# A change to a kernel

A Trainium2 kernel in Tile. Each change is traced through the code before it is run; then its result is given, and at the end why.

## The inputs

From the reference program:

~~~python
D_MODEL = 1024
BATCH = 1
SEQ = 1024
DEPTH = 1
N_META = 16
BLOCK = 128
PAD = BLOCK - N_META
WINDOW = 128
A_HEADS = 8
A_KV_HEADS = 2
A_HEAD_DIM = 64
B_HEADS = 8
B_HEAD_DIM = 64
B_Q_RANK = 256
B_KV_RANK = 128
IDX_HEADS = 4
IDX_DIM = 64
TOPK_MAX = 256
N_BUCKETS = 32
MAX_DISTANCE = 128
TOTAL_HEADS = A_HEADS + B_HEADS
D_FF = -(-8 * D_MODEL // (3 * 256)) * 256
EPS = 1e-6
NEG = -1e30
IN_WIDTHS = (A_HEADS * A_HEAD_DIM, A_KV_HEADS * A_HEAD_DIM, A_KV_HEADS * A_HEAD_DIM,
             B_Q_RANK, B_KV_RANK, IDX_HEADS * IDX_DIM, IDX_DIM, IDX_HEADS, 2 * D_MODEL)
IN_SPLITS = tuple(sum(IN_WIDTHS[:i + 1]) for i in range(len(IN_WIDTHS) - 1))
D_IN = sum(IN_WIDTHS)
kernel_name = "hybrid_gated_swa_sink_dsa_mla_block"
_drawn_inputs = setup_inputs
def setup_inputs(seed: int = 0) -> dict:
    key = jax.random.key(seed)
    ks = jax.random.split(key, 24)
    f32 = jnp.float32
    def dense(k, shape, fan_in):
        return jax.random.normal(k, shape, f32) * (fan_in ** -0.5)
    def gain(k, shape):
        return 1.0 + 0.05 * jax.random.normal(k, shape, f32)
    return {
        "x": jax.random.normal(ks[0], (BATCH, SEQ, D_MODEL), f32),
        "meta_tokens": jax.random.normal(ks[1], (N_META, D_MODEL), f32),
        "attn_norm_g": gain(ks[2], (DEPTH, D_MODEL)),
        "w_in": dense(ks[3], (DEPTH, D_MODEL, D_IN), D_MODEL),
        "b_gates": 0.02 * jax.random.normal(ks[4], (DEPTH, 2 * D_MODEL), f32),
        "q_norm_g": gain(ks[5], (DEPTH, B_Q_RANK)),
        "kv_norm_g": gain(ks[6], (DEPTH, B_KV_RANK)),
        "w_uq": dense(ks[7], (DEPTH, B_Q_RANK, B_HEADS * B_HEAD_DIM), B_Q_RANK),
        "w_uk": dense(ks[8], (DEPTH, B_KV_RANK, B_HEADS, B_HEAD_DIM), B_KV_RANK),
        "w_uv": dense(ks[9], (DEPTH, B_KV_RANK, B_HEADS, B_HEAD_DIM), B_KV_RANK),
        "idx_k_ln_g": gain(ks[10], (DEPTH, IDX_DIM)),
        "idx_k_ln_b": 0.02 * jax.random.normal(ks[11], (DEPTH, IDX_DIM), f32),
        "sinks": 0.5 * jax.random.normal(ks[12], (DEPTH, A_HEADS), f32),
        "rel_bias": 0.2 * jax.random.normal(ks[13], (N_BUCKETS, TOTAL_HEADS), f32),
        "w_branch_a": dense(ks[14], (DEPTH, A_HEADS * A_HEAD_DIM, D_MODEL), A_HEADS * A_HEAD_DIM),
        "w_branch_b": dense(ks[15], (DEPTH, B_HEADS * B_HEAD_DIM, D_MODEL), B_HEADS * B_HEAD_DIM),
        "w_out": dense(ks[16], (DEPTH, D_MODEL, D_MODEL), D_MODEL),
        "ffn_norm_g": gain(ks[17], (DEPTH, D_MODEL)),
        "w_ffn_gate": dense(ks[18], (DEPTH, D_MODEL, D_FF), D_MODEL),
        "w_ffn_up": dense(ks[19], (DEPTH, D_MODEL, D_FF), D_MODEL),
        "w_ffn_down": dense(ks[20], (DEPTH, D_FF, D_MODEL), D_FF),
        "final_norm_g": gain(ks[21], (D_MODEL,)),
    }
def setup_inputs(seed=0):
    import zlib
    import numpy as np
    out = dict(_drawn_inputs(seed))
    spreads = {}
    factors = {'attn_norm_g': 3.31,
     'b_gates': 8.0,
     'q_norm_g': 8.0,
     'kv_norm_g': 7.14,
     'idx_k_ln_g': 5.895,
     'idx_k_ln_b': 8.0,
     'sinks': 64.0,
     'rel_bias': 2.898,
     'ffn_norm_g': 6.502}
    for name, (base, spread) in spreads.items():
        noise = np.random.default_rng([zlib.crc32(name.encode()), seed]).standard_normal(out[name].shape)
        drawn = base * np.exp(spread * noise) if base else spread * noise
        out[name] = jnp.asarray(drawn.astype(out[name].dtype))
    for name, factor in factors.items():
        out[name] = (out[name] * factor).astype(out[name].dtype)
    return out
~~~

## The kernel

This version passes the check below. Parts that the changes do not touch are left out, as marked.

~~~python
from contextlib import ExitStack
import numpy as np
import concourse.bass as bass
from concourse import mybir
from concourse.masks import make_identity
F32 = mybir.dt.float32
F32R = mybir.dt.float32r
BF = mybir.dt.bfloat16
I32 = mybir.dt.int32
AF = mybir.ActivationFunctionType
ALU = mybir.AluOpType
AX = mybir.AxisListType
PSUM = bass.MemoryType.PSUM
DRAM = bass.MemoryType.DRAM
P = 128
D = 1024
KC = D // P
T = 1024
NB = T // P
NM = 16
C = NM + T
# ... lines 22 to 26 left out
EPS = 1e-6
NBUCK = 32
NT = 383
UNIT = 1024
# ... lines 31 to 33 left out
def width(j):
    return NM + P * (j + 1)
def pieces(n):
# ... lines 37 to 39 left out
        out.append(step)
        n -= step
    out.append(n)
    out = out[::-1]
    res, at = [], 0
    for s in out:
# ... lines 46 to 66 stand in the diff
        nc = self.nc
        if scale is None:
            nc.scalar.copy(hi, ps)
        else:
            nc.scalar.activation(hi, ps, AF.Copy, scale=scale)
        if lo_pool:
            nc.gpsimd.tensor_sub(lo, ps, hi.bitcast(F32))
        elif scale is None:
            nc.vector.tensor_sub(lo, ps, hi.bitcast(F32))
        else:
            nc.vector.scalar_tensor_tensor(lo, ps, scale, hi.bitcast(F32), op0=ALU.mult, op1=ALU.subtract)
    def spread(self, ps, hi, lo, scale):
        nc = self.nc
        hv = hi.rearrange("p (m e) q -> p m e q", e=2)
        lv = lo.rearrange("p (m e) q -> p m e q", e=2)
# ... lines 82 to 117 stand in the diff
        return out
    def mm3(self, ps, terms, start=True, stop=True):
        nc = self.nc
        n = len(terms)
        for i, (lh, ll, rh, rl) in enumerate(terms):
            nc.tensor.matmul(ps, lh, rh, start=start and i == 0, stop=False)
            nc.tensor.matmul(ps, lh, rl, start=False, stop=False)
            nc.tensor.matmul(ps, ll, rh, start=False, stop=stop and i == n - 1)
    def rsqrt(self, pool, v, n, tag):
        nc = self.nc
        y = pool.tile([P, n], F32, name=f"{tag}_y", tag=f"{tag}_y", bufs=1)
        a = pool.tile([P, n], F32, name=f"{tag}_a", tag=f"{tag}_a", bufs=1)
        yi = y.bitcast(I32)
        nc.vector.tensor_scalar(yi, v.bitcast(I32), 1, None, op0=ALU.logical_shift_right)
        nc.vector.tensor_scalar(yi, yi, -1.0, float(0x5F3759DF), op0=ALU.mult, op1=ALU.add)
        for _ in range(3):
            nc.vector.tensor_mul(a, y, y)
            nc.vector.scalar_tensor_tensor(a, a, -0.5, v, op0=ALU.mult, op1=ALU.mult)
            nc.vector.scalar_tensor_tensor(y, a, 1.5, y, op0=ALU.add, op1=ALU.mult)
        return y
    def run(self):
        self.phase1()
        self.phase_b()
        self.phase_mix()
        self.phase_ffn()
    def setup(self, tmp):
        nc, I, const = self.nc, self.I, self.const
# ... lines 145 to 151 left out
        self.zero = const.tile([P, 1], F32, name="zero")
        nc.vector.memset(self.zero, 0.0)
        raw = tmp.tile([rows, P], F32, name="vraw")
        at = 0
# ... lines 156 to 160 left out
        for k, name in enumerate(("idx_k_ln_g", "idx_k_ln_b")):
            for o in range(2):
                nc.scalar.dma_start(ln[k:k + 1, 64 * o:64 * o + 64], I[name])
        nc.scalar.dma_start(self.sink, I["sinks"].to_broadcast([P, 8]))
        pt = self.tp.tile([P, 512], F32, name="tp", tag="tp")
        nc.tensor.transpose(pt[:, :rows], raw, self.ident[:rows, :rows])
        nc.vector.tensor_copy(self.vec, pt[:, :rows])
        pt = self.tp.tile([P, 512], F32, name="tp", tag="tp")
# ... lines 169 to 171 left out
        nc.vector.tensor_scalar(self.vec[:, g:g + 16], self.vec[:, g:g + 16], 0.5, None, op0=ALU.mult)
        g = self.col["q_norm_g"]
        nc.vector.tensor_scalar(self.vec[:, g:g + 2], self.vec[:, g:g + 2], 0.125, None, op0=ALU.mult)
    def bias_tables(self, tmp):
        nc, I = self.nc, self.I
        self.bias_dram = [self.dr.tile([P, 8, NT], F32, name=f"bias_dram{k}") for k in range(2)]
        hot = tmp.tile([NBUCK, 2, NT], F32, name="hot")
# ... lines 179 to 196 stand in the diff
        self.nc.sync.dma_start(dst, skew)
    def phase1(self):
        nc, I = self.nc, self.I
        self.bqkv_dram = self.dr.tile([P, NB + 1, 384], F32, name="bqkv_dram")
        self.gate_dram = self.dr.tile([16, P, T], F32, name="gate_dram")
        self.oa_dram = self.dr.tile([P, 4, T], F32, name="oa_dram")
# ... lines 203 to 212 stand in the diff
            self.scores = [None] + [scp.tile([P, width(j)], F32, name=f"score{j}") for j in range(1, NB)]
# ... lines 214 to 232 stand in the diff
        self.xtiles = {}
        for b in (0, 1, 2, 3, NB, 4, 5, 6, 7):
            n = NM if b == NB else P
            t = self.xtiles[b] = xp.tile([n, D], F32, name=f"x{b}")
            nc.sync.dma_start(t, I["meta_tokens"] if b == NB else I["x"][0][P * b:P * b + P, :])
    def norm_x(self, xp):
        nc, I = self.nc, self.I
        gcol = self.col["attn_norm_g"]
        tiles = self.xtiles
        st = [xp.tile([P, 5], F32, name=f"ss{h}") for h in range(2)]
# ... lines 243 to 245 left out
        for half in range(2):
            blocks = list(range(4 * half, 4 * half + 4)) + ([NB] if half == 0 else [])
            ss = st[half]
# ... lines 249 to 256 left out
            for k in range(KC):
                pt = self.tp.tile([P, 512], F32, name="tp", tag="tp")
                for i in range(4):
                    nc.tensor.transpose(pt[:, P * i:P * i + P], tiles[4 * half + i][:, P * k:P * k + P], self.ident)
                cols = slice(NM + 512 * half, NM + 512 * half + 512)
                self.split(pt, self.xt_hi[:, k, cols], self.xt_lo[:, k, cols], scale=self.vec[:, gcol + k:gcol + k + 1])
            if half == 0:
                pt = self.tp.tile([P, 512], F32, name="tp", tag="tp")
                for k in range(KC):
                    nc.tensor.transpose(pt[:, NM * k:NM * k + NM], tiles[NB][:, P * k:P * k + P], self.ident[:NM, :NM])
                mv = xp.tile([P, KC, NM], F32, name="mv")
                nc.vector.tensor_mul(mv, pt[:, :P].rearrange("p (k t) -> p k t", k=KC),
                                     self.vec[:, gcol:gcol + KC].unsqueeze(2).to_broadcast([P, KC, NM]))
                self.split(mv, self.xt_hi[:, :, :NM], self.xt_lo[:, :, :NM])
    def tok(self, b):
        return slice(0, NM) if b == NB else slice(NM + P * b, NM + P * b + P)
    def x_terms(self, b, w, wcols):
        c = self.tok(b)
        return [(self.xt_hi[:, k, c], self.xt_lo[:, k, c], w[k][0][:, wcols], w[k][1][:, wcols]) for k in range(KC)]
    def win(self, lo, n):
# ... lines 277 to 283 stand in the diff
        iq = ip.tile([P, NB, 256], F32, name="iq")
        for b in [NB] + list(range(NB)):
            n = NM if b == NB else P
            ps = self.mm.tile([P, 512], F32, name="ps", tag="ps")
            lo = 68 if b == NB else 0
            self.mm3(ps[:n, lo:324], self.x_terms(b, w, slice(lo, 324)))
# ... lines 290 to 292 left out
            nc.vector.tensor_scalar(iw[:, b, :], ps[:, 320:324], 1.0 / 16, None, op0=ALU.mult)
            if b == 0:
                continue
            nc.scalar.copy(iq[:, b, :], ps[:, :256])
        NBP = NB + 1
        mu = ip.tile([P, NBP], F32, name="mu")
# ... lines 299 to 305 stand in the diff
        nc.vector.tensor_scalar(var, var, 1.0 / 64, EPS, op0=ALU.mult, op1=ALU.add)
        r = self.rsqrt(ip, var, NBP, "rk")
        ikd = ip.tile([P, NBP, 2, 64], F32, name="ikd")
# ... lines 309 to 315 stand in the diff
            for i, b in enumerate(bs):
                nc.tensor.transpose(pt[:, n * i:n * i + n], ikd[:n, b].rearrange("p o d -> p (o d)"), self.ident[:n, :n])
            c = slice(self.tok(bs[0]).start, self.tok(bs[-1]).stop)
            nc.vector.tensor_scalar(val[:, c], pt[:, :n * len(bs)], self.lnT[:, 0:1], self.lnT[:, 1:2], op0=ALU.mult, op1=ALU.add)
            nc.scalar.copy(ikT[:, c], val[:, c])
# ... lines 321 to 327 stand in the diff
                nc.tensor.transpose(pt[:, P * h:P * h + P], dup[:, h].rearrange("p o d -> p (o d)"), self.ident)
            iqt = [ip.tile([P, 4, P], F32R, name=nm, tag=nm, bufs=2) for nm in ("iqh", "iql")]
            self.split(pt.rearrange("p (h q) -> p h q", h=4), *iqt)
            for h in range(4):
                r = ip.tile([P, C], F32, name="relu", tag="relu", bufs=2)
                for at, n in pieces(W):
                    ps = self.sp.tile([P, 512], F32, name="s", tag="s")
                    nc.tensor.matmul(ps[:, :n], iqt[0][:, h, :], ikT[:, at:at + n], start=True, stop=False)
                    nc.tensor.matmul(ps[:, :n], iqt[1][:, h, :], ikT[:, at:at + n], start=False, stop=True)
                    nc.scalar.activation(r[:, at:at + n], ps[:, :n], AF.Relu)
                wcol = iw[:, j, h:h + 1]
                s = self.scores[j]
                if h == 0:
                    nc.vector.tensor_scalar(s, r[:, :W], wcol, None, op0=ALU.mult)
                else:
                    nc.vector.scalar_tensor_tensor(s, r[:, :W], wcol, s, op0=ALU.mult, op1=ALU.add)
            self.causal(self.scores[j][:, W - P:], P, 0, LOW)
    def causal(self, ap, n, off, fill):
        self.nc.gpsimd.affine_select(out=ap, in_=ap, pattern=[[-1, n]], compare_op=ALU.is_ge, fill=fill, base=off, channel_multiplier=1)
    def window_masks(self):
        b = self.bt_a
        g = self.nc.gpsimd
        g.affine_select(out=b, in_=b, pattern=[[0, 8], [-1, 256]], compare_op=ALU.is_ge, fill=NEG, base=P, channel_multiplier=1)
        g.affine_select(out=b, in_=b, pattern=[[0, 8], [1, 256]], compare_op=ALU.is_gt, fill=NEG, base=0, channel_multiplier=-1)
# ... lines 352 to 400 stand in the diff
                for m in range(2):
                    self.feature_cols(ps[:, m, :], wq, slice(P * m, P * m + P), NM + 256 * u, 256)
                self.spread(ps, qhi, qlo[0], 0.125)
                for b in range(2 * u, 2 * u + 2):
                    self.window_block(ap, g, b, (qhi, qlo[0]), ka[g])
    def window_block(self, ap, g, b, q, ka):
        nc = self.nc
        qc = slice(P * (b % 2), P * (b % 2) + P)
        W = 144 if b == 0 else 256
        k0 = NM + P * (b - 1) if b else 0
        pr = ap.tile([P, 4, 256], F32, name="pa", tag="pa", bufs=2)
        mx = ap.tile([P, 4], F32, name="mxa", tag="mxa", bufs=2)
        for hp in range(2):
            ps = self.sp.tile([P, 512], F32, name="s", tag="s")
# ... lines 415 to 422 stand in the diff
        es = ap.tile([P, 4], F32, name="esa", tag="esa", bufs=2)
        nm = ap.tile([P, 4], F32, name="nma", tag="nma", bufs=2)
        su = ap.tile([P, 4], F32, name="sua", tag="sua", bufs=2)
        nc.vector.tensor_scalar(nm, mx, -1.0, None, op0=ALU.mult)
        nc.vector.tensor_add(es, self.sink[:, 4 * g:4 * g + 4], nm)
        nc.scalar.activation(es, es, AF.Exp)
        for h in range(4):
            nc.scalar.activation(pr[:, h, :W], pr[:, h, :W], AF.Exp, bias=nm[:, h:h + 1], accum_out=su[:, h:h + 1])
        nc.vector.tensor_add(su, su, es)
        nc.vector.reciprocal(su, su)
        for h in range(4):
            nc.gpsimd.tensor_scalar(pr[:, h, :W], pr[:, h, :W], su[:, h:h + 1], 1.0, op0=ALU.mult, op1=ALU.mult)
        acc = self.pv.tile([P, 512], F32, name="pv", tag="pv")
        tiles = [(NB, 0, NM), (0, NM, P)] if b == 0 else [(b - 1, 0, P), (b, P, P)]
        for i, (blk, at, n) in enumerate(tiles):
            pt = self.tp.tile([P, 512], F32, name="tp", tag="tp")
# ... lines 439 to 451 left out
    def merge_heads(self, pool, acc, o):
        nc = self.nc
        _, nh, nq = acc.shape
# ... lines 455 to 460 left out
    def select_topk(self, ap):
# ... lines 462 to 476 left out
        def count(js, op, at=None):
            for j in js:
                junk = ap.tile([P, C], BF, name="cj", tag="cj", bufs=1)
                nc.vector.tensor_scalar(junk[:, :width(j)], self.scores[j], (thr if at is None else at)[:, j - 1:j], None,
                                        op0=op, op1=ALU.add, accum_out=cnt[:, j - 1:j])
        def signs(js):
            for j in js:
                junk = ap.tile([P, C], BF, name="sj", tag="sj", bufs=1)
                nc.scalar.activation(junk[:, :width(j)], self.scores[j], AF.Sign, bias=thr[:, j - 1:j], scale=-1.0,
                                     accum_out=cnt[:, j - 1:j])
# ... lines 487 to 500 left out
        def flush(ap_):
            a_ = aux[:, :ap_.shape[1]]
            nc.vector.scalar_tensor_tensor(a_, ap_, -1.0, ap_, op0=ALU.mult, op1=ALU.max)
            nc.vector.scalar_tensor_tensor(ap_, a_, 1.1754944e-38, ap_, op0=ALU.is_ge, op1=ALU.mult)
        flush(thr)
        up = ap.tile([P, n], F32, name="up")
        nc.vector.scalar_tensor_tensor(up, thr, -1.0, thr, op0=ALU.mult, op1=ALU.max)
        nc.vector.scalar_tensor_tensor(up, up, 1.2 * 2.0 ** -24, thr, op0=ALU.mult, op1=ALU.add)
# ... lines 509 to 513 left out
        nc.vector.scalar_tensor_tensor(ua, ca, float(TOPK), ua, op0=ALU.is_ge, op1=ALU.mult)
        nc.vector.tensor_add(ta, ta, ua)
        count(range(1, NB), ALU.is_gt)
        nc.vector.tensor_scalar(cnt, cnt, -1.0, float(TOPK), op0=ALU.mult, op1=ALU.add)
        for j in range(1, NB):
# ... lines 519 to 526 stand in the diff
            nc.vector.scalar_tensor_tensor(eq[:, :W], s, t, eq[:, :W], op0=ALU.is_gt, op1=ALU.add)
            nc.vector.tensor_scalar(self.mask[j], eq[:, :W], -1.0, -NEG, op0=ALU.add, op1=ALU.mult)
            self.causal(self.mask[j][:, W - P:], P, 0, NEG)
    def gates(self):
# ... lines 531 to 555 stand in the diff
        self.clear(self.vm.rearrange("p h d -> p (h d)"))
        self.kvp = self.b_es.enter_context(self.pool("kv"))
        self.kv0 = self.keys_values(self.kvp, 0)
# ... lines 559 to 568 stand in the diff
            qlo = [wp.tile([P, 4, 256], F32R, name=f"qlo{k}") for k in range(2)]
            for t in qlo:
                self.clear_lo(t)
            self.unit = 0
            for g in range(2):
                kb, vb = self.keys_values(self.kvp, 1) if g else self.kv0
                for sb in range(4):
                    self.sparse_block(wp, g, sb, kb, vb, pm, qlo[sb % 2])
        self.b_es.close()
        self.mask_es.close()
    def latents(self, bp, lp):
        nc = self.nc
        qn = [bp.tile([P, 2, T], F32R, name=f"qn{k}") for k in range(2)]
        ck = [bp.tile([P, C], F32R, name=f"ck{k}") for k in range(2)]
        gq, gk = self.col["q_norm_g"], self.col["kv_norm_g"]
        for bs in ([NB], [0, 1, 2, 3], [4, 5, 6, 7]):
            n = NM if bs[0] == NB else P
            raw = lp.tile([P, 4, 384], F32, name="braw", tag="braw", bufs=2)
            nc.sync.dma_start(raw[:n, :len(bs), :], self.bqkv_dram[:n, bs[0]:bs[-1] + 1, :])
            for c in range(3):
                if n == NM and c < 2:
                    continue
                pt = self.tp.tile([P, 512], F32, name="tp", tag="tp")
                for i, b in enumerate(bs):
                    nc.tensor.transpose(pt[:, n * i:n * i + n], raw[:n, i, P * c:P * c + P], self.ident[:n, :n])
                if c < 2:
                    cols = slice(P * bs[0], P * bs[-1] + P)
                    self.split(pt, qn[0][:, c, cols], qn[1][:, c, cols], scale=self.vec[:, gq + c:gq + c + 1])
                else:
                    cols = slice(self.tok(bs[0]).start, self.tok(bs[-1]).stop)
                    self.split(pt[:, :n * len(bs)], ck[0][:, cols], ck[1][:, cols], scale=self.vec[:, gk:gk + 1])
        return qn, ck
    def keys_values(self, bp, g):
        nc = self.nc
        ck, wuk, wuv = self.lat[1], self.wuk, self.wuv
        kb = bp.tile([P, 4, C], F32R, name="kb", tag="kb")
        vb = bp.tile([P, NB, 4, 2, 64], F32R, name="vb", tag="vb")
        for m in range(2):
            wc = slice(256 * g + P * m, 256 * g + P * m + P)
            at = 0
            for n in SPL:
# ... lines 610 to 616 stand in the diff
            ps = self.mm.tile([P, 2, 256], F32, name="ps", tag="ps")
            n = NM if b == NB else P
            for i in range(1 if b == NB else 2):
                c = self.tok(b + i)
                self.mm3(ps[:n, i, :], [(ck[0][:, c], ck[1][:, c], wuv[0][0][:, wc], wuv[0][1][:, wc])])
            if b == NB:
                vm = self.vm.rearrange("p (m e) (o d) -> p m e o d", e=2, o=2)
                src = ps[:NM, 0, :].rearrange("p (m e d) -> p m e d", e=2, d=64)
                for e in range(2):
                    t = bp.tile([NM, 2, 2, 64], F32R, name=f"vt{e}", tag=f"vt{e}", bufs=1)
                    self.split(src[:, :, e, :], t[:, :, 0, :], t[:, :, 1, :])
                    nc.scalar.copy(vm[32 * e:32 * e + NM, :, e], t.bitcast(F32))
            else:
                src = ps.rearrange("p b (h d) -> p b h d", h=4)
                self.split(src, vb[:, b:b + 2, :, 0, :], vb[:, b:b + 2, :, 1, :])
        return kb, vb
    def sparse_block(self, wp, g, sb, kb, vb, pm, qlo):
        nc = self.nc
        qn, wuq = self.lat[0], self.wuq
        col = 256 * sb
        qhi = wp.tile([P, 4, 256], F32R, name="qhi", tag="qhi", bufs=2)
        ps = self.mm.tile([P, 2, 256], F32, name="ps", tag="ps")
        for m in range(2):
            wc = slice(256 * g + P * m, 256 * g + P * m + P)
            self.mm3(ps[:, m, :], [(wuq[k][0][:, wc], wuq[k][1][:, wc], qn[0][:, k, col:col + 256], qn[1][:, k, col:col + 256])
# ... lines 642 to 644 left out
        for par in range(2):
            j = 2 * sb + par
            nw = min(256, width(j))
            t = wp.tile([P, 4, 256], F32, name=f"near{par}", tag=f"near{par}", bufs=1)
            nc.gpsimd.tensor_add(t[:, :, :nw], self.bt_b[:, 4 * g:4 * g + 4, 256 - nw:],
                                 self.mask[j][:, width(j) - nw:].unsqueeze(1).to_broadcast([P, 4, nw]))
            near.append(t)
        for pair in range(2):
            pmq = wp.tile([P, 2, 64], F32, name="pmq", tag="pmq", bufs=2)
            nc.gpsimd.memset(pmq, 0.0)
# ... lines 655 to 661 stand in the diff
    def softmax_row(self, wp, j, q, h, qc, kb, near, p, pmq):
        nc = self.nc
        W = width(j)
        nw = min(256, W)
        st = wp.tile([P, 4], F32, name="st", tag="st", bufs=6)
        init = LOW
        for at, n in pieces(W):
            ps = self.sp.tile([P, 512], F32, name="s", tag="s")
            for k in range(2):
                nc.tensor.matmul(ps[:, :n], q[k][:, h, qc:qc + P], kb[:, h, at:at + n], start=k == 0, stop=k == 1)
            cut = max(at, min(at + n, W - nw))
            for lo, hi in ((at, cut), (cut, at + n)):
                if lo == hi:
                    continue
                in1 = near[:, h, lo - (W - nw):hi - (W - nw)] if lo >= W - nw else self.mask[j][:, lo:hi]
                nc.vector.tensor_tensor_reduce(out=p[:, lo:hi], in0=ps[:, lo - at:hi - at], in1=in1, scale=1.0, scalar=init,
# ... lines 678 to 682 left out
        for dst, src in ((pmq, p[:, :NM]), (p[:, NM:W], p[:, NM:W])):
            nc.gpsimd.tensor_scalar(dst, src, st[:, 3:4], 1.0, op0=ALU.mult, op1=ALU.mult)
    def weighted_values(self, bp2, g, sb, pair, prs, pmq, vb, pm):
# ... lines 686 to 688 left out
        acc = self.pv.tile([P, 2, 256], F32, name="pv", tag="pv")
        pt = self.tp.tile([P, 512], F32, name="tp", tag="tp")
        for par in range(2):
            nc.tensor.transpose(pt[:64, P * par:P * par + P], pmq[:, par, :], self.ident)
        self.split(pt[:64, :256], pmt[0][:64], pmt[1][:64])
        for e in range(2):
            h = 2 * pair + e
            for r in range(0, 2 * sb + 2, 2):
                last = r == 2 * sb
                pt = self.tp.tile([P, 512], F32, name="tp", tag="tp")
                slots = [(r, 0), (r, 1), (r + 1, 1)] if last else [(r, 0), (r, 1), (r + 1, 0), (r + 1, 1)]
                for i, (rr, par) in enumerate(slots):
                    nc.tensor.transpose(pt[:, P * i:P * i + P], prs[par, e][:, NM + P * rr:NM + P * rr + P], self.ident)
                n = P * len(slots)
                t = [bp2.tile([P, 512], F32R, name=nm, tag=nm, bufs=3) for nm in ("pth", "ptl")]
                self.split(pt[:, :n], t[0][:, :n], t[1][:, :n])
# ... lines 705 to 711 left out
            for k in range(2):
                nc.tensor.matmul(acc[:, e, :], self.vm[:, h, :], pmt[k], start=False, stop=k == 1)
        o = bp2.tile([P, 1, 256], F32, name="o", tag="o", bufs=2)
        self.merge_heads(bp2, acc, o)
        self.split(o[:, 0, :], *[t[:, 2 * g + pair, 256 * sb:256 * sb + 256] for t in self.ob], lo_pool=True)
# ... lines 717 to 722 stand in the diff
            with self.pool("mixw", side="right") as op:
                oa = [op.tile([P, 4, T], F32R, name=f"oa{k}") for k in range(2)]
                for c in range(4):
                    raw = op.tile([P, T], F32, name="oraw", tag="oraw", bufs=1)
                    nc.sync.dma_start(raw, self.oa_dram[:, c, :])
                    self.split(raw, oa[0][:, c, :], oa[1][:, c, :], lo_pool=True)
                o = [oa, self.ob]
                for m in range(KC):
                    if m % 2 == 0:
                        w = [self.weights(wp, I[nm][0][:, P * m:P * m + 256].rearrange("(k p) n -> p k n", p=P))
                             for nm in ("w_branch_a", "w_branch_b")]
                    mc = slice(P * (m % 2), P * (m % 2) + P)
                    for half in range(2):
                        hc = slice(512 * half, 512 * half + 512)
                        s = []
                        for br in range(2):
                            gt = op.tile([P, 512], F32, name=f"g{br}", tag=f"g{br}", bufs=2)
                            nc.sync.dma_start(gt, self.gate_dram[8 * br + m, :, hc])
                            ps = self.mm.tile([P, 512], F32, name="ps", tag="ps")
# ... lines 742 to 757 left out
                        ps = self.mm.tile([P, 512], F32, name="ps", tag="ps")
# ... lines 759 to 761 left out
    def row_scale(self, pool, blocks, tag):
        nc = self.nc
        n = len(blocks)
        ss = pool.tile([P, n], F32, name=f"{tag}_ss", tag=f"{tag}_ss")
# ... lines 766 to 770 left out
    def phase_ffn(self):
        nc, I = self.nc, self.I
# ... lines 773 to 775 left out
        with self.pool("fw") as wp:
            for half in range(2):
# ... lines 778 to 783 left out
                for k in range(KC):
                    pt = self.tp.tile([P, 512], F32, name="tp", tag="tp")
                    for i in range(4):
                        nc.tensor.transpose(pt[:, P * i:P * i + P], xs[i][:, P * k:P * k + P], self.ident)
                    cols = slice(512 * half, 512 * half + 512)
# ... lines 789 to 791 left out
            for f0 in range(0, NF, G):
# ... lines 793 to 796 left out
                for i, half in order:
                    hc = slice(512 * half, 512 * half + 512)
                    pg, pu = [self.mm.tile([P, 512], F32, name="ps", tag="ps") for _ in range(2)]
                    for ps, w in zip((pg, pu), ws[i]):
                        self.mm3(ps, [(w[k][0], w[k][1], hn[0][:, k, hc], hn[1][:, k, hc]) for k in range(KC)])
                    sg = wp.tile([P, 512], F32, name="sg", tag="sg", bufs=2)
                    nc.scalar.activation(sg, pg, AF.Silu)
                    nc.vector.tensor_mul(sg, sg, pu)
                    self.split(sg, act[0][:, i, hc], act[1][:, i, hc])
                wd = self.weights(w2, I["w_ffn_down"][0][P * f0:P * (f0 + G), :].rearrange("(k p) n -> p k n", p=P))
                for b in range(NB):
                    bc = slice(P * b, P * b + P)
                    for nh in range(2):
                        nc_ = slice(512 * nh, 512 * nh + 512)
                        ps = self.sp.tile([P, 512], F32, name="s", tag="s")
                        self.mm3(ps, [(act[0][:, i, bc], act[1][:, i, bc], wd[i][0][:, nc_], wd[i][1][:, nc_]) for i in range(G)])
                        h = self.h1[:, b, nc_]
                        nc.vector.tensor_add(h, ps, h)
                    if f0 + G == NF:
                        r = self.row_scale(wp, [b], f"rf{b % 2}")
                        y = wp.tile([P, D], F32, name="y", tag=f"xs{b % 2}", bufs=1)
# ... lines 818 to 823 stand in the diff
def bucket_onehot():
    d = np.maximum(255 - np.arange(NT), 0)
    half = NBUCK // 2
    large = half + (np.log(np.maximum(d, 1).astype(np.float32) / half) / np.float32(np.log(128 / half)) * (NBUCK - half)).astype(np.int32)
    b = np.where(d < half, d, np.minimum(large, NBUCK - 1))
    hot = np.zeros((NBUCK, 2, NT), np.float32)
    hot[b, :, np.arange(NT)] = 1.0
    hot[NBUCK - 1, 1, :] -= 1.0
    return hot
def kernel(**inputs):
# ... lines 834 to 839 left out
    I = {k: nc.dram_tensor(f"in_{k}", a.shape, mybir.dt.from_np(a.dtype), kind="ExternalInput").ap() for k, a in arrays.items()}
# ... lines 841 to 845 left out
~~~

## The check

Each version is built for the chip and then run in the instruction-level simulator with its race detector on. The run must end, and the outputs must be finite and agree with the reference within bounds. A version can fail by a data race, a semaphore race, a deadlock, NaN or inf, wrong values, a read of memory that it has not written, or a refusal by the build. The simulator fills memory that was never written with NaN and refuses most reads of bytes that still belong to an earlier tile. Tile gives a tile its slot at its first write; tiles of one tag take their slots in the order in which the code first writes them, while other ready work may be reordered; a deadlock over slots is found when the kernel is built.

## Change 1, to the kernel above

~~~diff
--- before.py
+++ after.py
@@ -46,21 +46,22 @@
         res.append((at, s))
         at += s
     return res
-def block_kernel(tc, nc, I, out, dbg=None):
-    dbg = dbg or {}
+def block_kernel(tc, nc, I, out):
     es = ExitStack()
     with es:
-        mm = es.enter_context(tc.tile_pool(name="mm", bufs=3, space=PSUM))
-        sp = es.enter_context(tc.tile_pool(name="sp", bufs=2, space=PSUM))
-        tp = es.enter_context(tc.tile_pool(name="tp", bufs=2, space=PSUM))
-        pv = es.enter_context(tc.tile_pool(name="pv", bufs=1, space=PSUM))
         dr = es.enter_context(tc.tile_pool(name="dr", bufs=1, space=DRAM))
         const = es.enter_context(tc.tile_pool(name="const", bufs=1))
-        Program(tc, nc, I, out, dbg, mm, sp, tp, pv, dr, const).run()
+        Program(tc, nc, I, out, dr, const).run()
 class Program:
-    def __init__(self, tc, nc, I, out, dbg, mm, sp, tp, pv, dr, const):
-        self.tc, self.nc, self.I, self.out, self.dbg = tc, nc, I, out, dbg
-        self.mm, self.sp, self.tp, self.pv, self.dr, self.const = mm, sp, tp, pv, dr, const
+    def __init__(self, tc, nc, I, out, dr, const):
+        self.tc, self.nc, self.I, self.out, self.dr, self.const = tc, nc, I, out, dr, const
+        self.ps_es = ExitStack()
+    def psum(self, mm, sp, tp, pv):
+        self.ps_es.close()
+        for name, n in (("mm", mm), ("sp", sp), ("tp", tp), ("pv", pv)):
+            if n:
+                pool = self.ps_es.enter_context(self.tc.tile_pool(name=name, bufs=n, space=PSUM, reuse_waits="tile"))
+                setattr(self, name, pool)
     def pool(self, name, bufs=1, side=None):
         return self.tc.tile_pool(name=name, bufs=bufs, side=side, reuse_waits="tile")
     def split(self, ps, hi, lo, scale=None, lo_pool=False):
@@ -82,36 +83,40 @@
         for e in range(2):
             own, other = slice(64 * e, 64 * e + 64), slice(64 - 64 * e, 128 - 64 * e)
             nc.scalar.activation(hv[own, :, e, :], ps[own], AF.Copy, scale=scale)
-            nc.vector.scalar_tensor_tensor(lv[own, :, e, :], ps[own], scale, hv[own, :, e, :].bitcast(F32),
+            nc.vector.scalar_tensor_tensor(lv[:64, :, e, :], ps[own], scale, hv[own, :, e, :].bitcast(F32),
                                            op0=ALU.mult, op1=ALU.subtract)
             nc.gpsimd.tensor_scalar(hv[other, :, e, :], hv[own, :, e, :].bitcast(F32), 1.0, 1.0, op0=ALU.mult, op1=ALU.mult)
     def clear(self, ap):
         self.nc.gpsimd.tensor_copy(ap, self.zero.to_broadcast([P, ap.shape[1]]))
     def clear_lo(self, lo):
-        lv = lo.rearrange("p (m e) q -> p m e q", e=2)
-        for e in range(2):
-            other = slice(64 - 64 * e, 128 - 64 * e)
-            for m in range(lv.shape[1]):
-                self.nc.gpsimd.tensor_copy(lv[other, m, e, :], self.zero[other].to_broadcast([64, lv.shape[3]]))
-    def stack(self, ps, own, hi_at, dst):
-        nc = self.nc
-        h, l = slice(64 * hi_at, 64 * hi_at + 64), slice(64 - 64 * hi_at, 128 - 64 * hi_at)
-        nc.scalar.copy(dst[h], ps[own])
-        nc.vector.tensor_sub(dst[l], ps[own], dst[h].bitcast(F32))
-    def weights(self, pool, src, tag="w", bufs=None, raw_pool=None):
-        nc = self.nc
-        p, kc, n = src.shape
-        per = min(kc, max(1, UNIT // n))
+        v = lo.rearrange("p h q -> p (h q)")[64:]
+        self.nc.gpsimd.tensor_copy(v, self.zero[64:].to_broadcast([64, v.shape[1]]))
+    def stack(self, ps, own, dst):
+        nc = self.nc
+        if own.start == 0:
+            nc.scalar.copy(dst[:64], ps[own])
+            nc.vector.tensor_sub(dst[64:], ps[own], dst[:64].bitcast(F32))
+        else:
+            nc.scalar.copy(dst[64:], ps[own])
+            nc.gpsimd.tensor_scalar(dst[:64], dst[64:].bitcast(F32), 1.0, 1.0, op0=ALU.mult, op1=ALU.mult)
+            nc.vector.tensor_sub(dst[64:], ps[own], dst[64:].bitcast(F32))
+    def weights(self, pool, src, tag="w", unit=UNIT, raw_bufs=2, bufs=None):
+        nc = self.nc
+        srcs = src if isinstance(src, list) else [src]
+        p, kc = srcs[0].shape[:2]
+        n = sum(a.shape[2] for a in srcs)
+        per = min(kc, max(1, unit // n))
         out = []
         for k0 in range(0, kc, per):
             kn = min(per, kc - k0)
             t = []
-            for nm, dt in (("raw", F32), ("hi", F32R), ("lo", F32R)):
-                pl, tg, bf = (raw_pool or pool, "w", 2) if nm == "raw" else (pool, tag, bufs)
-                size = UNIT if tg == "w" else per * n
-                tl = pl.tile([p, size], dt, name=f"{tg}_{nm}", tag=f"{tg}_{nm}", bufs=bf)
+            for nm, dt, bf in (("raw", F32, raw_bufs), ("hi", F32R, bufs), ("lo", F32R, bufs)):
+                tl = pool.tile([p, unit], dt, name=f"{tag}_{nm}", tag=f"{tag}_{nm}", bufs=bf)
                 t.append(tl[:, :kn * n].rearrange("p (k n) -> p k n", k=kn))
-            nc.sync.dma_start(t[0], src[:, k0:k0 + kn, :])
+            at = 0
+            for a in srcs:
+                nc.sync.dma_start(t[0][:, :, at:at + a.shape[2]], a[:, k0:k0 + kn, :])
+                at += a.shape[2]
             nc.scalar.copy(t[1], t[0])
             nc.gpsimd.tensor_sub(t[2], t[0], t[1].bitcast(F32))
             out += [(t[1][:, k, :], t[2][:, k, :]) for k in range(kn)]
@@ -179,18 +184,12 @@
         nc.scalar.dma_start(hot, I["c_hot"])
         rb = tmp.tile([NBUCK, 16], F32, name="rb")
         nc.scalar.dma_start(rb, I["rel_bias"])
-        rbb = tmp.tile([NBUCK, 16, P], F32, name="rbb")
-        nc.vector.tensor_copy(rbb, rb.unsqueeze(2).to_broadcast([NBUCK, 16, P]))
         for k in range(2):
-            tv = tmp.tile([P, 8, NT], F32, name="tv", tag="tv")
-            for h in range(8):
-                ps = self.mm.tile([P, 512], F32, name="ps", tag="ps")
-                nc.tensor.matmul(ps[:, :NT], rbb[:, 8 * k + h, :], hot[:, k, :], start=True, stop=True)
-                if h % 2:
-                    nc.scalar.copy(tv[:, h, :], ps[:, :NT])
-                else:
-                    nc.vector.tensor_copy(tv[:, h, :], ps[:, :NT])
-            nc.sync.dma_start(self.bias_dram[k], tv)
+            ps = self.sp.tile([P, 512], F32, name="s", tag="s")
+            nc.tensor.matmul(ps[:8, :NT], rb[:, 8 * k:8 * k + 8], hot[:, k, :], start=True, stop=True)
+            tv = tmp.tile([8, NT], F32, name="tv", tag="tv", bufs=2)
+            nc.vector.tensor_copy(tv, ps[:8, :NT])
+            nc.scalar.dma_start(self.bias_dram[k].rearrange("p h n -> h p n"), tv.unsqueeze(1).to_broadcast([8, P, NT]))
     def load_bias(self, dst, k):
         src = self.bias_dram[k][:, :, :]
         skew = bass.AP(tensor=src.tensor, offset=src.offset + 127, ap=[[8 * NT - 1, P], [NT, 8], [1, 256]])
@@ -203,10 +202,10 @@
         self.mask_es = ExitStack()
         maskp = self.mask_es.enter_context(self.pool("mask"))
         self.mask = [maskp.tile([P, width(j)], BF, name=f"mask{j}") for j in range(NB)]
+        self.psum(3, 2, 2, 1)
         self.xt_es = ExitStack()
         xtp = self.xt_es.enter_context(self.pool("xt", side="right"))
-        self.wp = self.xt_es.enter_context(self.pool("w1", bufs=4, side="right"))
-        self.gp = self.xt_es.enter_context(self.pool("gt", bufs=2, side="right"))
+        self.wp = self.xt_es.enter_context(self.pool("w1", side="right"))
         self.xt_hi = xtp.tile([P, KC, C], F32R, name="xt_hi")
         self.xt_lo = xtp.tile([P, KC, C], F32R, name="xt_lo")
         with self.pool("scores") as scp:
@@ -214,19 +213,19 @@
             with self.pool("x") as xp, self.pool("setup") as tmp:
                 self.load_x(xp)
                 self.setup(tmp)
+                self.bias_tables(tmp)
                 self.norm_x(xp)
-                self.bias_tables(tmp)
-            with self.pool("bta") as bta:
-                with self.pool("idx") as ip:
-                    self.indexer(ip)
+            with self.pool("idx") as ip:
+                self.indexer(ip)
+            with self.pool("topk") as tk:
                 with self.pool("swa") as ap:
-                    self.bt_a = bta.tile([P, 8, 256], F32, name="bt_a")
+                    self.bt_a = ap.tile([P, 8, 256], F32, name="bt_a")
                     self.load_bias(self.bt_a, 0)
                     self.window_masks()
                     self.proj_tokens(ap)
                     self.window_attention(ap)
-                    self.select_topk(ap)
                     self.gates()
+                self.select_topk(tk)
         self.after_gates()
     def load_x(self, xp):
         nc, I = self.nc, self.I
@@ -277,7 +276,7 @@
         return self.I["w_in"][0][:, lo:lo + n].rearrange("(k p) n -> p k n", p=P)
     def indexer(self, ip):
         nc, I = self.nc, self.I
-        w = self.weights(self.wp, self.win(1152, 324))
+        w = self.weights(ip, self.win(1152, 324), unit=648, bufs=4)
         ik = ip.tile([P, NB + 1, 64], F32, name="ik")
         nc.gpsimd.memset(ik[:, NB, :], 0.0)
         iw = ip.tile([P, NB, 4], F32, name="iw")
@@ -299,7 +298,7 @@
         nc.vector.tensor_reduce(mu, ik, axis=AX.X, op=ALU.add)
         nc.vector.tensor_scalar(mu, mu, 1.0 / 64, None, op0=ALU.mult)
         nc.vector.tensor_sub(ik, ik, mu.unsqueeze(2).to_broadcast([P, NBP, 64]))
-        sq = ip.tile([P, NBP, 64], F32, name="sq")
+        sq = ip.tile([P, NBP, 64], F32, name="sq", tag="relu", bufs=2)
         nc.vector.tensor_mul(sq, ik, ik)
         var = ip.tile([P, NBP], F32, name="var")
         nc.vector.tensor_reduce(var, sq, axis=AX.X, op=ALU.add)
@@ -309,7 +308,7 @@
         for o in range(2):
             nc.vector.tensor_mul(ikd[:, :, o, :], ik, r.unsqueeze(2).to_broadcast([P, NBP, 64]))
         ikT = ip.tile([P, C], F32R, name="ikT")
-        val = ip.tile([P, C], F32, name="ikval")
+        val = ip.tile([P, C], F32, name="ikval", tag="relu", bufs=2)
         for bs in ([NB], [0, 1, 2, 3], [4, 5, 6, 7]):
             pt = self.tp.tile([P, 512], F32, name="tp", tag="tp")
             n = NM if bs[0] == NB else P
@@ -321,7 +320,7 @@
             nc.vector.tensor_sub(ikT[64:, c], val[64:, c], ikT[64:, c].bitcast(F32))
         for j in range(1, NB):
             W = width(j)
-            dup = ip.tile([P, 4, 2, 64], F32, name="iqd", tag="iqd", bufs=2)
+            dup = ip.tile([P, 4, 2, 64], F32, name="iqd", tag="iqd", bufs=1)
             nc.gpsimd.tensor_copy(dup, iq[:, j, :].rearrange("p (h d) -> p h d", h=4).unsqueeze(2).to_broadcast([P, 4, 2, 64]))
             pt = self.tp.tile([P, 512], F32, name="tp", tag="tp")
             for h in range(4):
@@ -352,49 +351,48 @@
     def proj_tokens(self, ap):
         nc = self.nc
         NBP = NB + 1
-        wa = self.weights(self.wp, self.win(640, 256))
-        wb = self.weights(self.wp, self.win(896, 256))
         va = self.va = ap.tile([P, NBP, 2, 2, 64], F32R, name="va")
         self.clear(va[:, NB].rearrange("p g o d -> p (g o d)"))
         ss = ap.tile([P, NBP, 2], F32, name="ssq")
         nc.vector.memset(ss, 1.0)
-        for b in [NB] + list(range(NB)):
-            n = NM if b == NB else P
-            ps = self.mm.tile([P, 512], F32, name="ps", tag="ps")
-            self.mm3(ps[:n, :256], self.x_terms(b, wa, slice(0, 256)))
-            self.mm3(ps[:n, 256:], self.x_terms(b, wb, slice(0, 256)))
-            src = ps[:n, :P].rearrange("p (h d) -> p h d", h=2)
-            self.split(src, va[:n, b, :, 0, :], va[:n, b, :, 1, :])
-            raw = ap.tile([P, 384], F32, name="bqkv", tag="pa", bufs=2)
-            nc.scalar.activation(raw[:n, :256], ps[:n, P:384], AF.Square, accum_out=ss[:n, b, 0:1])
-            nc.scalar.activation(raw[:n, 256:], ps[:n, 384:], AF.Square, accum_out=ss[:n, b, 1:2])
-            sb = ss[:, b, :]
-            nc.vector.tensor_scalar(sb[:, 0:1], sb[:, 0:1], 1.0 / 256, EPS, op0=ALU.mult, op1=ALU.add)
-            nc.vector.tensor_scalar(sb[:, 1:2], sb[:, 1:2], 1.0 / 128, EPS, op0=ALU.mult, op1=ALU.add)
-            r = self.rsqrt(ap, sb, 2, "rb")
-            nc.vector.tensor_scalar(raw[:n, :256], ps[:n, P:384], r[:n, 0:1], None, op0=ALU.mult)
-            nc.vector.tensor_scalar(raw[:n, 256:], ps[:n, 384:], r[:n, 1:2], None, op0=ALU.mult)
-            nc.sync.dma_start(self.bqkv_dram[:n, b, :], raw[:n, :])
+        for part in range(2):
+            n0 = 256 if part == 0 else 128
+            cols = [self.win(768, 256)] if part == 0 else [self.win(640, 128), self.win(1024, 128)]
+            w = self.weights(self.wp, cols, tag="wa", unit=512, bufs=4)
+            for b in list(range(NB)) + ([NB] if part else []):
+                n = NM if b == NB else P
+                ps = self.mm.tile([P, 512], F32, name="ps", tag="ps")
+                self.mm3(ps[:n, :256], self.x_terms(b, w, slice(0, 256)))
+                if part:
+                    src = ps[:n, :P].rearrange("p (h d) -> p h d", h=2)
+                    self.split(src, va[:n, b, :, 0, :], va[:n, b, :, 1, :])
+                raw = ap.tile([P, 256], F32, name="bqkv", tag="bqkv", bufs=2)[:n, :n0]
+                s1 = ss[:, b, part:part + 1]
+                src = ps[:n, 256 - n0:256]
+                nc.scalar.activation(raw, src, AF.Square, accum_out=s1[:n])
+                nc.vector.tensor_scalar(s1, s1, 1.0 / n0, EPS, op0=ALU.mult, op1=ALU.add)
+                r = self.rsqrt(ap, s1, 1, "rb")
+                nc.vector.tensor_scalar(raw, src, r[:n], None, op0=ALU.mult)
+                nc.sync.dma_start(self.bqkv_dram[:n, b, 256 * part:256 * part + n0], raw)
     def feature_cols(self, ps, w, wcols, lo, n):
         self.mm3(ps, [(w[k][0][:, wcols], w[k][1][:, wcols], self.xt_hi[:, k, lo:lo + n], self.xt_lo[:, k, lo:lo + n])
                       for k in range(KC)])
     def window_attention(self, ap):
         nc = self.nc
-        wk = self.weights(self.wp, self.win(512, 128))
-        ka = [[ap.tile([P, C], F32R, name=f"ka{g}{o}") for o in range(2)] for g in range(2)]
+        wk = self.weights(self.wp, self.win(512, 128), tag="wa", unit=512, bufs=4)
+        ka = [ap.tile([P, C], F32R, name=f"ka{g}") for g in range(2)]
         at = 0
         for n in SPL:
             ps = self.mm.tile([P, 512], F32, name="ps", tag="ps")
             self.feature_cols(ps[:, :n], wk, slice(0, P), at, n)
             for g in range(2):
-                for o in range(2):
-                    self.stack(ps[:, :n], slice(64 * g, 64 * g + 64), o, ka[g][o][:, at:at + n])
+                self.stack(ps[:, :n], slice(64 * g, 64 * g + 64), ka[g][:, at:at + n])
             at += n
         qlo = [ap.tile([P, 4, 256], F32R, name=f"qlo{k}") for k in range(1)]
         for t in qlo:
             self.clear_lo(t)
         for g in range(2):
-            wq = self.weights(self.wp, self.win(256 * g, 256))
+            wq = self.weights(self.wp, self.win(256 * g, 256), tag="wa", unit=512, bufs=4)
             for u in range(4):
                 qhi = ap.tile([P, 4, 256], F32R, name="qhi", tag="qhi", bufs=1)
                 ps = self.mm.tile([P, 2, 256], F32, name="ps", tag="ps")
@@ -415,8 +413,8 @@
             for e in range(2):
                 h = 2 * hp + e
                 s = ps[:, 256 * e:256 * e + W]
-                nc.tensor.matmul(s, q[0][:, h, qc], ka[e][:, k0:k0 + W], start=True, stop=False)
-                nc.tensor.matmul(s, q[1][:, h, qc], ka[e][:, k0:k0 + W], start=False, stop=True)
+                nc.tensor.matmul(s, q[0][:, h, qc], ka[:, k0:k0 + W], start=True, stop=False)
+                nc.tensor.matmul(s, q[1][:, h, qc], ka[:, k0:k0 + W], start=False, stop=True)
                 nc.vector.tensor_tensor_reduce(out=pr[:, h, :W], in0=s, in1=self.bt_a[:, 4 * g + h, 256 - W:], scale=1.0,
                                                scalar=self.sink[:, 4 * g + h:4 * g + h + 1], op0=ALU.add, op1=ALU.max,
                                                accum_out=mx[:, h:h + 1])
@@ -519,8 +517,8 @@
             W = width(j)
             s = self.scores[j]
             t = thr[:, j - 1:j]
-            eq = ap.tile([P, C], BF, name="cj", tag="cj", bufs=1)
-            rank = ap.tile([P, C], mybir.dt.int16, name="rank", tag="pa", bufs=2)
+            eq = ap.tile([P, C], BF, name="sj", tag="sj", bufs=1)
+            rank = ap.tile([P, C], mybir.dt.int16, name="rank", tag="rank", bufs=1)
             nc.vector.tensor_scalar(eq[:, :W], s, t, None, op0=ALU.is_equal)
             nc.vector.tensor_tensor_scan(rank[:, :W], eq[:, :W], eq[:, :W], 0.0, op0=ALU.add, op1=ALU.max)
             nc.vector.scalar_tensor_tensor(eq[:, :W], rank[:, :W], cnt[:, j - 1:j], eq[:, :W], op0=ALU.is_le, op1=ALU.mult)
@@ -531,25 +529,22 @@
         nc = self.nc
         b0 = self.col["b_gates"]
         for u in range(8):
-            w = self.weights(self.wp, self.win(1476 + 256 * u, 256))
+            w = self.weights(self.wp, self.win(1476 + 256 * u, 256), unit=512, bufs=6)
             for m in range(2):
                 c = 2 * u + m
                 for half in range(2):
                     ps = self.mm.tile([P, 512], F32, name="ps", tag="ps")
                     self.feature_cols(ps, w, slice(P * m, P * m + P), NM + 512 * half, 512)
-                    t = self.gp.tile([P, 512], F32, name="gt", tag="gt")
+                    t = self.wp.tile([P, 512], F32, name="gt", tag="gt", bufs=2)
                     nc.scalar.activation(t, ps, AF.Tanh, scale=0.5, bias=self.vec[:, b0 + c:b0 + c + 1])
                     nc.sync.dma_start(self.gate_dram[c, :, 512 * half:512 * half + 512], t)
     def after_gates(self):
         nc, I = self.nc, self.I
         self.b_es = ExitStack()
         bp = self.bp = self.b_es.enter_context(self.pool("sla"))
-        self.bt_b = bp.tile([P, 8, 256], F32, name="bt_b")
-        self.load_bias(self.bt_b, 1)
-        wr = lambda a, tag: self.weights(bp, a, tag, raw_pool=self.wp)
-        self.wuq = wr(I["w_uq"][0].rearrange("(k p) n -> p k n", p=P), "wuq")
-        self.wuk = wr(I["w_uk"].rearrange("o c h d -> c o (h d)"), "wuk")
-        self.wuv = wr(I["w_uv"].rearrange("o c h d -> c o (h d)"), "wuv")
+        self.wuq = self.weights(bp, I["w_uq"][0].rearrange("(k p) n -> p k n", p=P), unit=512, bufs=4, raw_bufs=1)
+        self.wuk = self.weights(bp, I["w_uk"].rearrange("o c h d -> c o (h d)"), unit=512, bufs=4, raw_bufs=1)
+        self.wuv = self.weights(bp, I["w_uv"].rearrange("o c h d -> c o (h d)"), unit=512, bufs=4, raw_bufs=1)
         with self.pool("slr") as lp:
             self.lat = self.latents(bp, lp)
         self.vm = bp.tile([P, 4, P], F32R, name="vm")
@@ -559,10 +554,13 @@
         self.xt_es.close()
     def phase_b(self):
         nc, I = self.nc, self.I
+        self.psum(1, 3, 2, 2)
         self.ob_es = ExitStack()
         obp = self.ob_es.enter_context(self.pool("ob", side="right"))
         self.ob = [obp.tile([P, 4, T], F32R, name=f"ob{k}") for k in range(2)]
         with self.pool("slb", side="right") as wp:
+            self.bt_b = wp.tile([P, 8, 256], F32, name="bt_b")
+            self.load_bias(self.bt_b, 1)
             pm = [wp.tile([P, 256], F32R, name=f"pm{k}") for k in range(4)]
             for t in pm:
                 self.clear(t)
@@ -610,7 +608,7 @@
                 ps = self.mm.tile([P, 512], F32, name="ps", tag="ps")
                 self.mm3(ps[:, :n], [(wuk[0][0][:, wc], wuk[0][1][:, wc], ck[0][:, at:at + n], ck[1][:, at:at + n])])
                 for e in range(2):
-                    self.stack(ps[:, :n], slice(64 * e, 64 * e + 64), e, kb[:, 2 * m + e, at:at + n])
+                    self.stack(ps[:, :n], slice(64 * e, 64 * e + 64), kb[:, 2 * m + e, at:at + n])
                 at += n
         wc = slice(256 * g, 256 * g + 256)
         for b in [NB] + list(range(0, NB, 2)):
@@ -655,7 +653,7 @@
             prs = {}
             for e in range(2):
                 for par in range(2):
-                    p = prs[par, e] = wp.tile([P, C], F32, name="pb", tag="pb", bufs=6)
+                    p = prs[par, e] = wp.tile([P, C], F32, name="pb", tag="pb", bufs=8)
                     self.softmax_row(wp, 2 * sb + par, (qhi, qlo), 2 * pair + e, P * par, kb, near[par], p,
                                      pmq[:, par, 32 * e:32 * e + NM])
             self.weighted_values(wp, g, sb, pair, prs, pmq, vb, pm)
@@ -717,6 +715,7 @@
     def phase_mix(self):
         nc, I = self.nc, self.I
         self.h_es = ExitStack()
+        self.psum(4, 3, 1, 0)
         wp = self.wp = self.h_es.enter_context(self.pool("w2", bufs=4))
         with self.pool("mixed") as mp:
             mx = [mp.tile([P, KC, T], F32R, name=f"mx{k}") for k in range(2)]
@@ -818,6 +817,7 @@
                         nc.vector.scalar_tensor_tensor(y, self.h1[:, b, :], r[:, 0:1], gb, op0=ALU.mult, op1=ALU.mult)
                         nc.sync.dma_start(self.out[0, P * b:P * b + P, :], y)
         self.h_es.close()
+        self.ps_es.close()
 _INS = ["x", "meta_tokens", "attn_norm_g", "w_in", "b_gates", "q_norm_g", "kv_norm_g", "w_uq", "w_uk", "w_uv",
         "idx_k_ln_g", "idx_k_ln_b", "sinks", "rel_bias", "w_branch_a", "w_branch_b", "w_out", "ffn_norm_g",
         "w_ffn_gate", "w_ffn_up", "w_ffn_down", "final_norm_g"]
~~~

### Trace

1. The hunks in order.
- `block_kernel`/`psum`: the PSUM pools `mm, sp, tp, pv` are reopened per phase with `reuse_waits="tile"`.
- `spread`: the low part goes to `lv[:64]` for both `e`. `clear_lo` zeroes partitions 64–127.
- `stack`: high part always in 0–63, low part in 64–127, with a new GpSimd copy.
- `weights`: list sources, `unit`, `raw_bufs`, tags `{tag}_raw/hi/lo`.
- `bias_tables`: one `[8, 383]` matmul per `k` in `sp`, then a broadcast DMA to `bias_dram`.
- `phase1`: `psum(3,2,2,1)`; `w1` has pool `bufs=1`; `gp` is gone; a new pool `topk`; `select_topk` follows `gates`.
- `indexer`: weights in `ip`, `unit=648, bufs=4`; `sq` and `val` join tag `relu`; `iqd` gets `bufs=1`.
- `proj_tokens`: two parts, tag `wa`, tag `bqkv`.
- `window_attention`: one `ka` per group, tag `wa`.
- `select_topk`: `eq` on tag `sj`, `rank` on its own tag.
- `gates`: `unit=512, bufs=6`; `gt` in `wp`.
- `after_gates`: `wuq, wuk, wuv` share tag `w` in `bp`, `bufs=4, raw_bufs=1`; `bt_b` moves to `phase_b`.
- `phase_b`: `psum(1,3,2,2)`, `pb` with `bufs=8`. `phase_mix`: `psum(4,3,1,0)`. Final `ps_es.close()`.

2. PSUM counts. Each tile is 512 fp32, one bank. 3+2+2+1, 1+3+2+2 and 4+3+1+0 each give 8. With `mm=1` in `phase_b`, every `ps` of `keys_values` and `sparse_block` is read out before the next is written, so the slot frees. The FFN holds `pg, pu` together, 2 of 4 slots. With `pv=0`, `self.pv` names a closed pool; no printed line of the mix or FFN phase uses it.

3. Do the pool lifetimes still close? The PSUM pools opened inside `phase1` close at `phase_b`'s `psum` call, after `xt_es.close()`. The SBUF pools `mask`, `sla` and `kv` stay open across that call, but they live in another memory. The printed lines show no PSUM tile read after its pool closes: `kv0` is fully evacuated to `kb`, `vb`, `vm`. Whether the builder restricts closing order across memories is not in the printed lines.

4. The split product for q·k. For head parity `e`, `hv[own]` gets q_hi, and GpSimd copies it to `hv[other]`. So `qhi = [q_hi; q_hi]`. Now `qlo = [q_lo; 0]`, with the zeros written by `clear_lo` over `[64:]` for all 4×256 columns. `ka = [k_hi; k_lo]`. Matmul one gives q_hi·k_hi + q_hi·k_lo, matmul two gives q_lo·k_hi. This holds for both parities, so a single `ka[g]` suffices, and the caller passes `ka[g]`. `kb` follows the same layout and `softmax_row` contracts `q[k]` against it likewise.

5. Operands in `spread`, `e=1`. The inputs are `ps[64:128]` and `hv[64:128]`, both starting at partition 64, one from PSUM and one from SBUF. The output starts at partition 0. The Trainium skill, "VectorE: DVE Perf Modes", says the compiler compares the start partitions of the SBUF inputs; there is only one SBUF tensor input and `scale` is the immediate 0.125 in the printed call. The hang rule there also needs two SBUF inputs.

6. The new branch of `stack`, `own = 64:128`. ScalarE writes k_hi to `dst[64:]`. GpSimd reads it and writes `dst[:64]`, both in SBUF. VectorE then runs `tensor_sub(dst[64:], ps[own], dst[64:])`, exactly in place. Could the subtraction overwrite k_hi before GpSimd has copied it? All three instructions access the tile `dst`, and Tile tracks the write-after-read from the GpSimd read to the VectorE write. The order is copy, copy, subtract, and the result is [k_hi; k − k_hi]. For `own.start == 0` the SBUF input `dst[:64]` and `ps[:64]` both start at 0.

7. Slot counts in `weights`. Indexer: n=324, `per = 648//324 = 2`, 4 units of 648 elements, all live, `bufs=4`. `wa` with n=256: `per=2`, 4 units, `bufs=4`. Part 1 has two sources of 128: n=256, DMAs to columns 0:128 and 128:256. `wk`: n=128, `per=4`, 2 units. Each new set waits for the previous set's last matmul; its `hi` copies on ScalarE come later in code than every evacuation the earlier matmuls need, so no cycle forms. `gates`: 4 live of 6. In `bp`: `wuq` kc=2, n=512, `per=1`, 2 units; `wuk` and `wuv` one each. That is exactly 4 of 4 slots, all kept. The single raw slot frees after each `copy` and `tensor_sub`. In `w2` the pool's `bufs=4` applies and `unit=1024`, as before.

8. Tag `relu`, 2 slots. First writes run `sq`, `val`, then `r` per head. `sq` is released after the `var` reduce; `val` after the last `tensor_sub` into `ikT`, which the first relu matmuls already need. `sq` is 2304 bytes, under the slot of 1040×4 = 4160. `dup` with one slot is read by four transposes, then rewritten.

9. `proj_tokens` columns. `w_in` widths put V at 640:768, the q latent at 768:1024 and the kv latent at 1024:1152. Part 0: `n0=256`, `src = ps[:, 0:256]`, stored at columns 0:256. Part 1: `ps[:, :128]` is V, `src = ps[:n, 128:256]` is kv, stored at 256:384. Divisors 256 and 128 match the old code. For `b=8`, rows 16–127 of `s1` keep the memset 1.0, so `rsqrt` stays finite.

10. Is every byte of `bqkv_dram` that is read still written? The old loop was `[NB] + list(range(NB))` and stored `raw[:n, :]`, all 384 columns, also for block 8. The new loop is `list(range(NB)) + ([NB] if part else [])`. Block 8 therefore gets only `bqkv_dram[:16, 8, 256:384]`. In `latents`, the first trip `bs=[NB]` issues `dma_start(raw[:n, :len(bs), :], self.bqkv_dram[:n, bs[0]:bs[-1] + 1, :])`, that is `[:16, 8:9, 0:384]`. Columns 0:256 of those 16 rows, 16 KiB, have no writer.

11. What follows from that read? The DMA copies NaN fill into `raw[:16, 0, 0:256]`. The lines `if n == NM and c < 2: continue` skip both q chunks, and only `raw[:16, 0, 256:384]` is transposed. So no NaN enters a computation. The `dr` pool gives `bqkv_dram` a slot of its own with no earlier tile. The read still touches memory this version never wrote, which the check lists as a failure; whether a plain copy of such bytes is flagged is not settled by the printed lines, and the Trainium skill does not say.

12. `bias_tables`. `ps[h, n] = Σ rb[b, 8k+h]·hot[b, k, n]`, the same values. The destination `h p n` names each element once and the source repeats over p with step 0; the Trainium skill, "DMA: Bandwidth & Descriptors", allows a repeating source. The partition comes from dim 0. N=383 fits one bank. `load_bias` reads the same DRAM tensor later in code; for `bt_b` that is now `phase_b`, before `near` reads it.

13. `select_topk` now uses `tk` only; `scores` stays open and `eq` reuses `sj` after `signs`. SBUF in the window stage per partition: xt 66560, scores 18368, mask 9472, `wa` 20480, `w` 28672, `gt` 4096, `swa` about 47 KiB printed. That is about 192 KiB, and the tiles of `const`, `topk` and lines 439–460 are left out, so the total cannot be formed. `pb` grows by 8320 bytes after xt has closed.

14. Weighing. The slot counts close exactly and the arithmetic agrees. The riskiest ordering, the in-place subtraction in `stack`, is closed by the tracked read of `dst[64:]`. The open items are SBUF space, which cannot be summed, and the load of unwritten `bqkv_dram[:16, 8, 0:256]`. That load happens on every schedule, but its bytes are discarded by the `continue`, and unwritten memory only reads as NaN. The forecast is a narrow pass, with that read the main risk.

Verdict before the run: it passes the check (chance of passing: 52 in 100).

### Result

The version produced NaN or inf.

~~~text
NonfiniteError: bqkv_dram_60 has 4096 nan elements, 66.66666666666666%
~~~

## Trying a fix

Steps 10 and 11 found this fault: the 4096 NaN elements of `bqkv_dram_60` are the 16 × 256 unwritten ones, 66.67 % of the 16 × 384 loaded. The load itself is refused, so it must be limited to the columns that are written and used.

~~~diff
--- before.py
+++ after.py
@@ -583,5 +583,6 @@
             n = NM if bs[0] == NB else P
             raw = lp.tile([P, 4, 384], F32, name="braw", tag="braw", bufs=2)
-            nc.sync.dma_start(raw[:n, :len(bs), :], self.bqkv_dram[:n, bs[0]:bs[-1] + 1, :])
+            c0 = 256 if bs[0] == NB else 0
+            nc.sync.dma_start(raw[:n, :len(bs), c0:], self.bqkv_dram[:n, bs[0]:bs[-1] + 1, c0:])
             for c in range(3):
                 if n == NM and c < 2:
~~~

For block `NB` the load now takes columns 256:384, which part 1 writes and the only transpose of that trip reads. The other trips keep `c0 = 0` and read columns that both parts wrote. No tile or slot changes, so space is unaffected. The remaining risk is a fault in the later phases that the refused load hid, such as a race or a wrong value after the PSUM pools are reopened. Chance of passing: 86 in 100.

The patched version passed the check.

The run confirms that no load of `bqkv_dram` now covers bytes without a writer, and that no later fault stood behind it; the patched version was not run on a chip. The patch cures the fault: the values used are unchanged, and it gives up no overlap and no part of the change. The printed code shows no other load to mend.

## Why change 1 failed

The rule comes from the message: NaN in the region that a DMA reads from a tensor stops the run, whether or not the values are used later. The message names no instruction, but the passing run bears the reading out, since the patch alters that load alone.

Before the change the loop `[NB] + list(range(NB))` stored `raw[:n, :]`, all 384 columns, for block 8 too, so the same load was covered.

On a chip the stale bytes would go unused (not run), because `if n == NM and c < 2: continue` discards those columns.

The trace in hindsight. Step 10 found the exact bytes, and its 16 KiB is right. Step 11 noted that the read "touches memory this version never wrote, which the check lists as a failure", then left it open. Step 14 went wrong: "its bytes are discarded by the `continue`, and unwritten memory only reads as NaN." It assumed that NaN counts only once it enters arithmetic.

The printed terms pointed the other way: the check lists both NaN and a read of unwritten memory as failures, and this DMA runs on every schedule. A certain read listed as a failure should have outranked a pass, leaving open only under which name it would be reported.

In step 13 the printed `swa` tiles add to about 43 KiB, not 47, so the sum of the parts it lists is near 188 KiB, not 192. It also counts `topk` as left out, but that pool's tiles `cj`, `sj` and `rank`, about 6 KiB, are printed. The space concern was no fault: the patched version keeps the same pools and builds.

In step 8 the reason given for `val` is wrong: the first relu matmuls, of block 1, read only columns 0:272 of `ikT`, and the last `tensor_sub` writes columns 528:1040. The slot still frees, because that `tensor_sub` waits for no `relu` tile written after `val`.

To carry over. When a change drops a block or column range from the writes to a tile that a DMA reads later, such as a DRAM staging tile, compare every later load's slice with what is still written. A load that covers the gap fails the check even when the code skips those columns afterwards.
